# A change to a kernel

A Trainium2 kernel in Tile for eight cores. Each change is traced through the code before it is run; then its result is given, and at the end why.

## The inputs

From the reference program:

~~~python
D_MODEL = 1024
BATCH = 1
SEQ = 2048
DEPTH = 2
GRID_W = 64
CTX_LEN = 256
HEAD_DIM = 64
BLOCK_Q = 128
ROPE_THETA = 10000.0
EPS = 1e-6
NEG_INF = -1e30
A_HEADS = 8
A_KV_HEADS = 2
B_HEADS = 8
NA_ROWS = 8
NA_COLS = 16
C_HEADS = 4
D_HEADS = 8
D_KV_HEADS = 2
D_WINDOW = 128
MIX_EVEN = (A_HEADS + B_HEADS) * HEAD_DIM
MIX_ODD = C_HEADS * 2 * HEAD_DIM + D_HEADS * HEAD_DIM
EVEN_SPLITS = (A_HEADS * HEAD_DIM, A_KV_HEADS * HEAD_DIM, A_KV_HEADS * HEAD_DIM,
               B_HEADS * HEAD_DIM, B_HEADS * HEAD_DIM, B_HEADS * HEAD_DIM, MIX_EVEN)
ODD_SPLITS = (C_HEADS * 2 * HEAD_DIM, C_HEADS * 2 * HEAD_DIM, C_HEADS * 2 * HEAD_DIM,
              D_HEADS * HEAD_DIM, D_KV_HEADS * HEAD_DIM, D_KV_HEADS * HEAD_DIM, MIX_ODD)
IN_EVEN = sum(EVEN_SPLITS)
IN_ODD = sum(ODD_SPLITS)
N_EVEN = (DEPTH + 1) // 2
N_ODD = DEPTH // 2
SCALE = HEAD_DIM ** -0.5
kernel_name = 'hybrid_prefix_dit_block'
_drawn_inputs = setup_float32
def setup_float32(seed: int = 0) -> dict:
    key = jax.random.key(0)
    ks = jax.random.split(key, 17)
    f32 = jnp.float32
    def nrm(k, shape, s):
        return jax.random.normal(k, shape, f32) * s
    return {
        'x': nrm(ks[0], (BATCH, SEQ, D_MODEL), 1.0),
        'c': nrm(ks[1], (BATCH, D_MODEL), 1.0),
        'ctx': nrm(ks[2], (BATCH, CTX_LEN, D_MODEL), 1.0),
        'c_ctx': nrm(ks[3], (D_MODEL,), 1.0),
        'w_mod': nrm(ks[4], (DEPTH, D_MODEL, 3 * D_MODEL), 0.5 * D_MODEL ** -0.5),
        'b_mod': nrm(ks[5], (DEPTH, 3 * D_MODEL), 0.02),
        'w_in_even': nrm(ks[6], (N_EVEN, D_MODEL, IN_EVEN), D_MODEL ** -0.5),
        'w_out_even': nrm(ks[7], (N_EVEN, MIX_EVEN, D_MODEL), MIX_EVEN ** -0.5),
        'a_q_norm': 1.0 + nrm(ks[8], (N_EVEN, HEAD_DIM), 0.02),
        'a_k_norm': 1.0 + nrm(ks[9], (N_EVEN, HEAD_DIM), 0.02),
        'b_rpb': nrm(ks[10], (N_EVEN, B_HEADS, 2 * NA_ROWS - 1, 2 * NA_COLS - 1), 0.1),
        'w_in_odd': nrm(ks[11], (N_ODD, D_MODEL, IN_ODD), D_MODEL ** -0.5),
        'w_out_odd': nrm(ks[12], (N_ODD, MIX_ODD, D_MODEL), MIX_ODD ** -0.5),
        'c_lambda': nrm(ks[13], (N_ODD, 4, HEAD_DIM), 0.1),
        'c_subln': 1.0 + nrm(ks[14], (N_ODD, 2 * HEAD_DIM), 0.02),
        'd_sinks': nrm(ks[15], (N_ODD, D_HEADS), 0.5),
        'final_norm': 1.0 + nrm(ks[16], (D_MODEL,), 0.02),
    }
def setup_float32(seed=0):
    import zlib
    import numpy as np
    out = dict(_drawn_inputs(seed))
    spreads = {}
    factors = {'ctx': 3.459,
     'b_mod': 4.96,
     'a_q_norm': 8.0,
     'a_k_norm': 8.0,
     'b_rpb': 42.059,
     'c_lambda': 8.0,
     'c_subln': 37.469,
     'd_sinks': 64.0,
     'final_norm': 8.107}
    for name, (base, spread) in spreads.items():
        noise = np.random.default_rng([zlib.crc32(name.encode()), seed]).standard_normal(out[name].shape)
        drawn = base * np.exp(spread * noise) if base else spread * noise
        out[name] = jnp.asarray(drawn.astype(out[name].dtype))
    for name, factor in factors.items():
        out[name] = (out[name] * factor).astype(out[name].dtype)
    return out
def setup_inputs():
    return {k: jnp.asarray(v).astype(jnp.bfloat16) for k, v in setup_float32(0).items()}
~~~

## The kernel

This version passes the check below. Parts that the changes do not touch are left out, as marked.

~~~python
import numpy as np
import ml_dtypes
import concourse.bass as bass
from concourse import bass_isa, mybir
from concourse.kernels.custom_comms.mesh import tile_mesh_allgather_device, tile_mesh_alltoall_device
F32, BF = mybir.dt.float32, mybir.dt.bfloat16
AF = mybir.ActivationFunctionType
ALU = mybir.AluOpType
AX = mybir.AxisListType
RG = [list(range(8))]
NT = 288
EPS = 1e-6
# ... lines 13 to 22 left out
RC_MIN, RC_MAX = 1e-30, 1e25
# ... lines 24 to 34 left out
def _tables():
# ... lines 36 to 47 left out
    cst = np.concatenate([ident, blk, np.ones((128, 128)), perm, lo, up], axis=1)
# ... lines 49 to 51 left out
    for vi, (edge, b) in enumerate(var):
        for w, (c0, n) in enumerate(GRP):
            for r in range(4):
                for c in range(c0, c0 + n):
# ... lines 56 to 64 left out
                    ok = okr & (ka >= cs) & (ka < cs + 16)
                    m[ok, vi, GOFF[w] + r * n + (c - c0)] = 0.0
# ... lines 67 to 81 left out
def kernel(tc, ins, outs):
# ... lines 83 to 91 left out
    V, S, G, T = nc.vector, nc.scalar, nc.gpsimd, nc.tensor
    import contextlib
    with contextlib.ExitStack() as st:
        P1 = st.enter_context(tc.sbuf_pool(name="p1", bufs=1))
        PW = st.enter_context(tc.sbuf_pool(name="pw", bufs=1))
        P2 = st.enter_context(tc.sbuf_pool(name="p2", bufs=2))
        PP = st.enter_context(tc.sbuf_pool(name="pp", bufs=3))
# ... lines 99 to 118 left out
        def body(safe):
            pin[0] = False
            def wload(src, c0, n, tag, after=None):
                t = PW.tile([128, 8, n], BF, name=tag + "_w", tag=tag)
# ... lines 123 to 133 left out
            cstT = P1.tile([128, cst_np.shape[1] - 128], BF, name="cstT")
# ... lines 135 to 142 left out
            xc = PW.tile([128, 3, 1024], BF, name="xc", tag="x4")
# ... lines 144 to 149 left out
            for i, nm in enumerate(("a_q_norm", "a_k_norm")):
                nc.sync.dma_start(out=gain[i:i + 1, :].rearrange("o (a b) -> o a b", a=2), in_=dup(ins[nm][0, :]))
            zr = P1.tile([1, 560], BF, name="zr")
            G.memset(zr[:], 0.0)
# ... lines 154 to 162 left out
            G.memset(eps[:], EPS)
            scq = P1.tile([128, 1], F32, name="scq")
            G.memset(scq[0:64, :], 0.125)
            G.memset(scq[64:128, :], 1.0)
            mhalf = P1.tile([128, 8], F32, name="mhalf")
            G.memset(mhalf[:], -0.5)
            S.preload_act_table_set("natural_log_exp_and_others")
            rcs = P1.tile([128, 64], F32, name="rcs")
            G.memset(rcs[:], 1.0)
            shc = P1.tile([128, 1], F32, name="shc")
            G.memset(shc[:], -CD_SHIFT)
# ... lines 174 to 178 left out
            S.activation(out=ce[:], in_=cT[:, 0:16], func=AF.Exp, scale=-1.0)
            V.tensor_scalar(out=ce[:], in0=ce[:], scalar1=1.0, scalar2=None, op0=ALU.add)
# ... lines 181 to 184 left out
            for l in range(2):
                m_ = P1.tile([128, 8, 6], F32, name=f"mods{l}")
                mods.append(m_)
                modv.append(m_[:].rearrange("p r (j v) -> p (r j) v", j=3))
                sc1.append(P1.tile([128, 8, 2], F32, name=f"sc1{l}"))
            modms = [P1.tile([128, 3, 2], F32, name=f"modm{l}") for l in range(2)]
            def modulate(l):
# ... lines 192 to 196 left out
                V.tensor_tensor(out=modm[:], in0=mp[:, 0:6].rearrange("p (j v) -> p j v", j=3),
                                in1=cT[:, 16 + 3 * l:19 + 3 * l].unsqueeze(2).to_broadcast([128, 3, 2]), op=ALU.add)
                tile_mesh_allgather_device(tc, mods[l][:], modm[:].rearrange("p a b -> p (a b)"), "R p f -> S p R f", replica_groups=RG)
            def plus1(l):
                return V.tensor_scalar(out=sc1[l][:], in0=modv[l][:, 8:16], scalar1=1.0, scalar2=None, op0=ALU.add)
# ... lines 202 to 204 left out
            w_aq = wload(we, 0, 512, "x3b", modms[0][0:1, 0, 0:1])
# ... lines 206 to 218 left out
            G.memset(ssx[:], 1.0)
            pj = [PP.tile([128, 1024], BF, name="pj", tag="p") for _ in range(2)]
            S.activation(out=pj[0][:], in_=xin[:, 0, :], func=AF.Square, accum_out=ssx[:, 0:1])
            V.scalar_tensor_tensor(out=pj[1][:], in0=xin[:, 1, :], scalar=1.0, in1=xin[:, 1, :], op0=ALU.mult, op1=ALU.mult, accum_out=ssx[:, 1:2])
            S.activation(out=pj[0][0:32, :], in_=cin, func=AF.Square, accum_out=ssx[0:32, 2:3])
            rsx = P1.tile([128, 3], F32, name="rsx")
            S.activation(out=rsx[:], in_=ssx[:], func=AF.Ln, scale=1.0 / 1024, bias=eps[:])
            S.activation(out=rsx[:], in_=rsx[:], func=AF.Exp, scale=-0.5)
# ... lines 227 to 245 left out
            hc0 = P2.tile([128, 8, 32], F32, name="hc0", tag="rs")
            keep(V.tensor_tensor(out=hc0[:], in0=cp[:, 0:256].rearrange("p (k q) -> p k q", k=8), in1=sc1[0][:, :, 1:2].to_broadcast([128, 8, 32]), op=ALU.mult))
            G.tensor_tensor(out=h0[:, :, 256:NT], in0=hc0[:], in1=modv[0][:, 0:8, 1:2].to_broadcast([128, 8, 32]), op=ALU.add)
            for g in range(4):
# ... lines 250 to 254 left out
                for kk in range(2):
                    k = 2 * g + kk
                    if g % 2:
                        keep(S.activation(out=h0[:, k, 0:256], in_=sp[:, 256 * kk:256 * kk + 256], func=AF.Identity, scale=sc1[0][:, k, 0:1], bias=modv[0][:, k, 0:1]))
                    else:
                        keep(V.tensor_scalar(out=h0[:, k, 0:256], in0=sp[:, 256 * kk:256 * kk + 256], scalar1=sc1[0][:, k, 0:1], scalar2=modv[0][:, k, 0:1], op0=ALU.mult, op1=ALU.add))
# ... lines 261 to 263 left out
            def hmod(u, l):
                h = P1.tile([128, 8, NT], BF, name=f"h{l}", tag="h")
                for k in range(8):
                    if k % 2:
                        S.activation(out=h[:, k, 0:256], in_=u[:, k, 0:256], func=AF.Identity, scale=sc1[l][:, k, 0:1], bias=modv[l][:, k, 0:1])
                    else:
                        V.tensor_scalar(out=h[:, k, 0:256], in0=u[:, k, 0:256], scalar1=sc1[l][:, k, 0:1], scalar2=modv[l][:, k, 0:1], op0=ALU.mult, op1=ALU.add)
                hc = P2.tile([128, 8, 32], F32, name="hc", tag="rs")
                V.tensor_tensor(out=hc[:], in0=u[:, :, 256:NT], in1=sc1[l][:, :, 1:2].to_broadcast([128, 8, 32]), op=ALU.mult)
                V.tensor_tensor(out=h[:, :, 256:NT], in0=hc[:], in1=modv[l][:, 0:8, 1:2].to_broadcast([128, 8, 32]), op=ALU.add)
                return h
            def sqk(src, k):
                sq = P2.tile([128, NT], BF, name="sq", tag="sq")
                if k % 2:
                    S.activation(out=sq[:], in_=src[:, k, :], func=AF.Square)
# ... lines 279 to 288 left out
            def normrope(pss, g, e=G):
                R = range(len(pss))
                qg = [P2.tile([128, NT], BF, name="qg", tag="qn") for _ in R]
                sq = [P2.tile([128, NT], BF, name="sqn", tag="sq") for _ in R]
                for i in R:
                    S.activation(out=sq[i][:], in_=pss[i], func=AF.Square)
                    S.activation(out=qg[i][:], in_=pss[i], func=AF.Copy, scale=gq[:, g:g + 1])
                ss, rt = [a_tile() for _ in R], [a_tile() for _ in R]
                for i in R:
                    mm(ss[i][:, 0:NT], blk, sq[i][:], True, True)
                    mm(rt[i][:, 0:NT], perm, qg[i][:], True, True)
                rs = [P2.tile([128, NT], F32, name="rsn", tag="rs") for _ in R]
                t1 = [P2.tile([128, NT], F32, name="t1", tag="t1") for _ in R]
                t2 = [P2.tile([128, NT], F32, name="t2", tag="t2") for _ in R]
                for i in R:
                    S.activation(out=rs[i][:], in_=ss[i][:, 0:NT], func=AF.Ln, scale=1.0 / 64, bias=eps[:])
                    e.tensor_tensor(out=t1[i][:], in0=qg[i][:], in1=rope[:, 0, :], op=ALU.mult)
                    V.tensor_tensor(out=t2[i][:], in0=rt[i][:, 0:NT], in1=rope[:, 1, :], op=ALU.mult)
                for i in R:
                    S.activation(out=rs[i][:], in_=rs[i][:], func=AF.Exp, scale=-0.5)
                for i in R:
                    V.tensor_tensor(out=t2[i][:], in0=t1[i][:], in1=t2[i][:], op=ALU.add)
                return list(zip(t2, rs))
            aA = P1.tile([128, UA], BF, name="aA", tag="aA")
            G.memset(aA[:, 0:576], 0.0)
            G.memset(aA[64:65, 0:288], 1.0)
            G.memset(aA[0:1, 288:576], 1.0)
            G.memset(aA[:, 576:UA], 1.0)
            qr = P1.tile([128, 4, NT], BF, name="qr", tag="qr")
            qaug = P1.tile([128, 8, NT], BF, name="qaug", tag="qaug")
            G.memset(qaug[:], 0.0)
# ... lines 320 to 326 left out
            rps.append(jb_tile())
# ... lines 328 to 337 left out
            w_bv = wload(we, 1792, 512, "x3a", aA[0:1, 0:1])
# ... lines 339 to 343 left out
            w_z0 = wload(we, 2304, 1024, "x2", aA[0:1, 0:1])
# ... lines 345 to 348 left out
            tile_mesh_allgather_device(tc, rA[:], aA[:], "R p f -> S p R f", replica_groups=RG)
# ... lines 350 to 352 left out
            for j2 in range(2):
# ... lines 354 to 356 left out
                qps.append(ps)
            def qpair(j2):
# ... lines 359 to 362 left out
                G.tensor_copy(out=qaug[0:64, c:c + 2, :], in_=qr[0:64, c:c + 2, :])
                G.tensor_copy(out=qaug[64:128, 4 + c:6 + c, :], in_=qr[64:128, c:c + 2, :])
            mxn = P1.tile([128, 2, 4, 2], BF, name="mxn")
            def smax(heads, folded=()):
# ... lines 367 to 371 left out
                def fold(qt, o, i):
                    queue.append((qt, lambda: V.tensor_tensor(out=o, in0=o, in1=i, op=ALU.max)))
                def chunk(hh, qt, ch, mx, wd):
                    n = 512 if ch < 4 else 256
                    pss = [a_tile(), a_tile()]
                    for s in range(2):
                        r = slice(64 * s, 64 * s + 64)
# ... lines 379 to 382 left out
                        mm(pss[s][:, 0:n], qr[r, hh, 128 * qt:128 * qt + 128], kk, True, True)
                    for s in range(2):
                        if wd is None:
                            V.reduce_max(out=mx[:, s, ch:ch + 1], in_=pss[s][:, 0:n], axis=AX.X)
                        else:
                            S.copy(out=wd[:, ch, s, :], in_=pss[s][:, 0:n])
                def rows(hh):
                    rp = a_tile()
                    for qt in range(2):
                        mm(rp[64:65, 128 * qt:128 * qt + 128], mxn[:, 0, hh, qt:qt + 1], ident, qt == 0, True)
                        mm(rp[0:1, 128 * qt:128 * qt + 128], mxn[:, 1, hh, qt:qt + 1], ident, qt == 0, True)
                    V.tensor_copy(out=qaug[64:65, hh, 0:256], in_=rp[64:65, 0:256])
                    V.tensor_copy(out=qaug[0:1, 4 + hh, 0:256], in_=rp[0:1, 0:256])
                for hh in heads:
                    mxs = [P2.tile([128, 2, 5], F32, name=f"mx{t}", tag=f"mx{t}") for t in range(2)]
                    if hh in folded and wide is None:
                        wide = PW.tile([128, 2, 4, 2, 512], BF, name="wide", tag="x1")
                    for qt in range(2):
                        for ch in range(5):
                            wd = wide[:, qt] if hh in folded and ch < 4 else None
                            if wd is not None and ch == 0:
                                while any(t == qt for t, _ in queue):
                                    pop(1)
                            chunk(hh, qt, ch, mxs[qt], wd)
                            pop(2)
                            if wd is not None and ch in (1, 3):
                                fold(qt, wd[:, ch - 1], wd[:, ch])
                            if wd is not None and ch == 3:
                                w = wd[:, 0]
                                fold(qt, w, wd[:, 2])
                                for e in (256, 128):
                                    fold(qt, w[:, :, 0:e], w[:, :, e:2 * e])
                                queue.append((qt, lambda w=w, m=mxs[qt]: V.tensor_reduce(out=m[:, :, 3], in_=w[:, :, 0:128], axis=AX.X, op=ALU.max)))
                            yield
# ... lines 417 to 421 left out
                        def fin(mv=mxs[qt][:, :, 3:5] if hh in folded else mxs[qt][:], o=mxn[:, :, hh, qt]):
                            V.tensor_reduce(out=o, in_=mv, axis=AX.X, op=ALU.max, negate=True)
                        queue.append((3, fin))
                    late = hh
                pop(len(queue))
                yield
                rows(late)
                yield
            def chain(*gens):
                for g in gens:
                    yield from g
            def both(*gens):
                gens = list(gens)
                while gens:
                    for g in list(gens):
                        try:
                            yield next(g)
                        except StopIteration:
                            gens.remove(g)
            def weave(main, side, ratio):
                due = 0.0
                for _ in main:
                    due += ratio
                    while due >= 1.0:
                        due -= 1.0
                        next(side, None)
# ... lines 448 to 450 left out
            aB = P1.tile([128, 8, UB], BF, name="aB", tag="r2")
            G.memset(aB[:, :, 288:UB], 1.0)
            tB = P1.tile([128, 8, NT], BF, name="tB", tag="r1")
            n2b = P1.tile([16, 1], F32, name="n2b")
            h0w = P1.tile([128, 8, 3, 128], BF, name="h0w", tag="r4")
            rB = PW.tile([128, 8, UB], BF, name="rB", tag="x4")
            qs = None
            def bproj():
# ... lines 459 to 461 left out
                for h in range(0, 8, 2):
                    ps = s_tile()
                    for u in range(2):
                        proj2(w_bqk, 64 * (h + u), 512 + 64 * (h + u), h0, NT, ps[:, 512 * u:512 * u + 512])
                        yield
                    S.activation(out=tB[:, h:h + 2, :], in_=ps[:].rearrange("p (u e) -> p u e", u=2)[:, :, 0:NT], func=AF.Copy, scale=scq[:])
            def bproj2():
# ... lines 469 to 473 left out
                for w in range(3):
# ... lines 475 to 477 left out
                    yield
# ... lines 479 to 483 left out
                tile_mesh_alltoall_device(tc, rB[:], aB[:], "R p S f -> S p R f", replica_groups=RG)
# ... lines 485 to 489 left out
                yield
            def zgate(wz, h, n, z, mk=s_tile, w=512, order=(0, 2, 4, 6)):
                for m in order:
                    ps = mk()
                    for u in range(2):
                        proj(lambda k: wz[:, k, 128 * (m + u):128 * (m + u) + 128], lambda k: h[:, k, 0:n], n, ps[:, w * u:w * u + n], w == 512 or u == 0)
                        yield
                    pv = ps[:, 0:2 * w].rearrange("p (u e) -> p u e", u=2)[:, :, 0:n]
                    th = P2.tile([128, 2, NT], BF, name="th", tag="th")
                    S.activation(out=th[:, :, 0:n], in_=pv, func=AF.Tanh, scale=0.5)
                    V.scalar_tensor_tensor(out=z[:, m:m + 2, 0:n], in0=th[:, :, 0:n], scalar=1.0, in1=pv, op0=ALU.add, op1=ALU.mult)
# ... lines 501 to 505 left out
            yB = P1.tile([128, 8, NT], BF, name="yB", tag="r4")
            def onorm(acc, n, on, dup, col=None):
                rc = P2.tile([128, 6], F32, name="rc", tag="rc") if col is None else rcs[:, col:col + n]
# ... lines 509 to 514 left out
            def bprep():
                Kh[0], Qh[1] = qs[0:64], qs[64:128]
                G.tensor_copy(out=kxB[64:128], in_=rB[64:128, :, 384:416])
                G.tensor_copy(out=kxB[0:64], in_=qs[0:64, :, 384:416])
                tps = []
                for g in range(2):
                    vct = P2.tile([64, 4, 32], BF, name="vct", tag="vct")
                    G.tensor_copy(out=vct[:], in_=rB[0:64, 4 * g:4 * g + 4, 611:643])
                    tps.append(vct)
                yield
# ... lines 525 to 528 left out
                yield
            G.memset(vcB[:], 1.0)
# ... lines 531 to 533 left out
            class BStep:
                def __init__(self, p, j):
                    self.p, self.j = p, j
                    self.blocks = []
                    for u in range(2):
# ... lines 539 to 541 left out
                        lst = [("k", b, v0 + z) for z, b in enumerate(kb)] + [("x", 0, 0), ("x", 1, 0)]
                        self.blocks.append(lst[2 * j:2 * j + 2])
                    self.last = j == 2
                def psum(self):
# ... lines 546 to 552 left out
                    for z in range(2):
                        for w, (c0, m) in enumerate(GRP):
# ... lines 555 to 564 left out
                def stage(self, sp, sc):
                    for u in range(2):
                        n = 256 * len(self.blocks[u])
                        if n < 512:
                            G.memset(sc[:, 512 * u + n:512 * u + 512], -30000.0)
# ... lines 570 to 582 left out
                def values(self):
# ... lines 584 to 595 left out
                    return self.last
                def normalise(self):
                    self.on = PW.tile([128, 6, 2, 64], BF, name="onB", tag=("x3a", "x3b")[self.p % 2])
                    onorm(bacc[self.p][:, 0:390].rearrange("p (w e) -> p w e", w=6), 6, self.on[:], True, 6 * self.p)
                def gate(self):
# ... lines 601 to 603 left out
                    for w, (c0, n) in enumerate(GRP):
# ... lines 605 to 608 left out
            class BCtxStep:
# ... lines 610 to 614 left out
                def stage(self, sp, sc):
                    G.memset(sc[:, 512:1024], -30000.0)
# ... lines 617 to 628 left out
                def normalise(self):
                    self.on = P2.tile([128, 2, 2, 64], BF, name="onc", tag="on")
                    onorm(self.acc[:, 0:130].rearrange("p (w e) -> p w e", w=2), 2, self.on[:], True, 24)
                def gate(self):
# ... lines 633 to 636 left out
                    tile_mesh_alltoall_device(tc, yB[:], sB[:], "R p S f -> S p R f", replica_groups=RG)
            vcA = P1.tile([128, 2, 2, 65], BF, name="vcA")
            G.memset(vcA[:], 1.0)
# ... lines 640 to 642 left out
            def aprep():
                vcts = []
                for g in range(2):
                    vct = P2.tile([128, 4, 32], BF, name="vctA", tag="vctA")
                    V.tensor_copy(out=vct[:], in_=rA[:, 4 * g:4 * g + 4, 836:868])
                    vcts.append(vct)
# ... lines 649 to 651 left out
                yield
# ... lines 653 to 656 left out
                yield
# ... lines 658 to 667 left out
            class AStep:
# ... lines 669 to 685 left out
                def normalise(self):
                    acc4 = aacc[self.s, self.h0][:, 0:260].rearrange("p (i e) -> p i e", i=4)
                    on = self.on = P2.tile([128, 2, 2, 64], BF, name="onA", tag="on")
                    rc = P2.tile([128, 6], F32, name="rc", tag="rc")
# ... lines 690 to 692 left out
                def gate(self):
                    tp = jb_tile()
                    for qt in range(2):
                        tr(tp[:, 128 * qt:128 * qt + 128], self.on[:, qt].rearrange("p h d -> p (h d)"), ident)
                    m = (4 * self.s + self.h0) // 2
                    V.scalar_tensor_tensor(out=yT[:, m, 0:256], in0=tp[:, 0:256], scalar=0.5, in1=zT[:, m, 0:256], op0=ALU.mult, op1=ALU.mult)
            def acmax():
                mcx = P1.tile([128, 2], BF, name="mcx")
                for s in range(2):
                    r = slice(64 * s, 64 * s + 64)
                    pss = a_tile()
                    mm(pss[:, 0:256], qcx[r].rearrange("p a b -> p (a b)"), rA[r, :, 288 * s + 256:288 * s + 288], True, True)
                    V.tensor_reduce(out=mcx[:, s:s + 1], in_=pss[:, 0:256], axis=AX.X, op=ALU.max, negate=True)
                yield
# ... lines 707 to 711 left out
                yield
            class ACtxStep:
# ... lines 714 to 726 left out
                def normalise(self):
                    self.on = P2.tile([128, 2, 2, 64], BF, name="ona", tag="on")
                    onorm(self.acc[:, 0:130].rearrange("p (w e) -> p w e", w=2), 2, self.on[:], True)
                def gate(self):
# ... lines 731 to 733 left out
                    for s in range(2):
                        for par in range(2):
                            r = slice(64 * par, 64 * par + 64)
                            tv = tp[r, 128 * s:128 * s + 128].rearrange("p (t b q) -> p t b q", t=2, b=2)[:, :, par, :]
                            V.scalar_tensor_tensor(out=yT[r, 2 * s:2 * s + 2, 256:288], in0=tv, scalar=0.5, in1=zT[r, 2 * s:2 * s + 2, 256:288], op0=ALU.mult, op1=ALU.mult)
            def pipeline(steps, due, side=(), rate=0.0, lag=2):
                N, i, c = len(steps), 0, 0.0
                while i < N + lag or any(j >= i for j in due):
                    if i < N:
                        steps[i].scores()
                    for f in due.pop(i, []):
                        f()
                    c += rate
                    while c >= 1.0:
                        c -= 1.0
                        next(side, None)
                    if lag <= i < N + lag:
                        st_ = steps[i - lag]
                        if st_.values():
                            st_.normalise()
                            due.setdefault(i + 3, []).append(st_.gate)
                            if getattr(st_, "then", None):
                                st_.then(i, due)
                    i += 1
            def exact(groups, tags):
                for steps in groups:
                    w = PW.tile([128, 2, 1024], F32, name="wide", tag=tags[0])
                    mx_ = PW.tile([128, 1024], F32, name="rowmax", tag=tags[1])
                    sc, red = w[:, 0, :], w[:, 1, :]
                    for st_ in steps:
                        st_.stage(st_.psum(), sc)
                        G.partition_all_reduce(red, sc, 128, bass_isa.ReduceOp.max)
                        if st_ is steps[0]:
# ... lines 767 to 777 left out
                    else:
# ... lines 779 to 783 left out
                        steps[-1].sink = P2.tile([1, 1024], BF, name="sink", tag="rs")
                        S.activation(out=steps[-1].sink[:], in_=red[0:1, :], func=AF.Exp)
                    for st_ in steps:
                        st_.stage(st_.psum(), sc)
                        V.tensor_tensor(out=sc, in0=sc, in1=mx_[:], op=ALU.subtract)
                        st_.pt = PP.tile([128, 1024], BF, name="pts", tag="p")
                        S.activation(out=st_.pt[:], in_=sc, func=AF.Exp)
                        if st_.values():
                            st_.normalise()
                            st_.gate()
            bp = bproj()
            qpair(0)
            next(bp), next(bp)
            qpair(1)
            for vi, b in enumerate((0, 1, 2, 1, 2, 0, 1)):
                for w, (c0, n) in enumerate(GRP):
# ... lines 800 to 803 left out
                    tc.keep_in_program_order(G.tensor_tensor(out=o, in0=src, in1=o, op=ALU.add))
            next(bp), next(bp)
            side = chain(aprep(), smax((0, 1, 2, 3), (1, 2)), acmax())
            zg, pb = zgate(w_z0, h0, NT, zT), bprep()
            weave(chain(bp, bproj2(), (next(zg) for _ in range(5)), pb, zg), side, 1.7)
            V.tensor_reduce(out=shb[:], in_=rpl[:], axis=AX.X, op=ALU.max, negate=True)
# ... lines 810 to 814 left out
            if safe:
                later, bs = [bs[3 * p:3 * p + 3] for p in range(5)], []
            for i, st_ in enumerate(steps):
                mix.append(st_)
                if i % 3 and bs:
                    mix.append(bs.pop(0))
# ... lines 821 to 823 left out
            exact(later, ("x1", "x2"))
            order.__exit__(None, None, None)
            dgs = P1.tile([128, 8, 128], BF, name="dgs", tag="r0")
            for m in range(8):
                G.tensor_scalar(out=dgs[:, m, :], in0=ident, scalar1=modv[1][:, 16 + m, 0:1], scalar2=None, op0=ALU.mult)
# ... lines 829 to 831 left out
            w_ckv = wload(wo, 512, 1024, "x2")
            w_dq = wload(wo, 1536, 512, "x3a", yB[0:1, 0, 0:1])
            w_cq = wload(wo, 0, 512, "x3b", yB[0:1, 0, 0:1])
            w_z1 = wload(wo, 2304, 1024, "x4", yB[0:1, 0, 0:1])
            for par in range(2):
                r = slice(64 * par, 64 * par + 64)
# ... lines 838 to 840 left out
            for m2 in range(4):
                for u in range(2):
# ... lines 843 to 845 left out
                    for v, (a, b) in enumerate(((0, 256), (256, NT))):
                        V.scalar_tensor_tensor(out=x1T[:, m, a:b], in0=ps[:, a:b], scalar=modv[0][:, 16 + m, v:v + 1], in1=xT[:, m, a:b], op0=ALU.mult, op1=ALU.add)
                    sq = sqk(x1T, m)
                    mm(ssn[:, 0:NT], ones, sq[:], m == 0, m == 7)
            rs1 = P2.tile([128, NT], F32, name="rs1", tag="rs")
            S.activation(out=rs1[:], in_=ssn[:, 0:NT], func=AF.Ln, scale=1.0 / 1024, bias=eps[:])
            rsb1 = P2.tile([128, NT], BF, name="rsb1", tag="rsb")
            S.activation(out=rsb1[:], in_=rs1[:], func=AF.Exp, scale=-0.5)
# ... lines 854 to 863 left out
            def rope1(ps, n, scl, dst):
                qn = P2.tile([128, NT], BF, name="qn", tag="qn")
                S.activation(out=qn[:, 0:n], in_=ps, func=AF.Copy, scale=scl)
                rt = a_tile()
                mm(rt[:, 0:n], perm, qn[:, 0:n], True, True)
                t1 = P2.tile([128, NT], BF, name="t1b", tag="t1")
                V.tensor_tensor(out=t1[:, 0:n], in0=qn[:, 0:n], in1=ropeb[:, 0, 0:n], op=ALU.mult)
                t2 = P2.tile([128, NT], BF, name="t2b", tag="t2")
                V.tensor_tensor(out=t2[:, 0:n], in0=rt[:, 0:n], in1=rope[:, 1, 0:n], op=ALU.mult)
                V.tensor_tensor(out=dst, in0=t1[:, 0:n], in1=t2[:, 0:n], op=ALU.add)
            ropeb = P1.tile([128, 1, NT], BF, name="ropeb")
            G.tensor_copy(out=ropeb[:, 0, :], in_=rope[:, 0, :])
            aD = P1.tile([128, UC], BF, name="aD")
            G.memset(aD[:, 288:UC], 1.0)
            aCt = P1.tile([128, 4, UC], BF, name="aCt", tag="tabs")
            aC = [aCt[:, h] for h in range(4)]
            rD = P1.tile([128, 8, UC], BF, name="rD", tag="r4")
            rC = [P1.tile([128, 8, UC], BF, name=f"rC{h}", tag=f"r{h}") for h in range(4)]
            for h in range(4):
                G.memset(aC[h][:, 288:UC], 1.0)
# ... lines 884 to 887 left out
            for t in range(2):
# ... lines 889 to 891 left out
                pvs.append(ps[:, o:o + 512])
# ... lines 893 to 897 left out
            tile_mesh_allgather_device(tc, rD[:], aD[:], "R p f -> S p R f", replica_groups=RG)
            for t in range(2):
                S.copy(out=aCt[:, :, 288 + 129 * t:288 + 129 * t + 128], in_=pvs[t].rearrange("p (h d) -> p h d", h=4))
            for h in range(4):
# ... lines 902 to 906 left out
                tile_mesh_allgather_device(tc, rC[h][:], aC[h], "R p f -> S p R f", replica_groups=RG)
            late = tc.keep_in_program_order
            fnb = P1.tile([128, 1024], BF, name="fnb", tag="aA")
            nc.sync.dma_start(out=fnb[:], in_=ins["final_norm"][:].partition_broadcast(128))
# ... lines 911 to 919 left out
            late(V.reduce_sum(out=ls[:], in_=lp[:], axis=AX.X))
            late(S.activation(out=ls[:], in_=ls[:], func=AF.Exp))
            lam = P1.tile([128, 1], F32, name="lam")
            late(V.scalar_tensor_tensor(out=lam[:], in0=ls[:, 0:1], scalar=LAM0, in1=ls[:, 1:2], op0=ALU.add, op1=ALU.subtract))
            skb = P1.tile([128, 8], BF, name="skb")
            nc.sync.dma_start(out=skb[:], in_=ins["d_sinks"][0, :].partition_broadcast(128))
            skm = P1.tile([128, 8], F32, name="skm")
            late(V.tensor_scalar(out=skm[:], in0=skb[:], scalar1=CD_SHIFT, scalar2=60.0, op0=ALU.subtract, op1=ALU.min))
            ske = P1.tile([128, 8], F32, name="ske")
            late(S.activation(out=ske[:], in_=skm[:], func=AF.Exp))
            skf = P1.tile([128, 8], F32, name="skf")
            late(V.tensor_scalar(out=skf[:], in0=skb[:], scalar1=60.0 + CD_SHIFT, scalar2=60.0 + CD_SHIFT, op0=ALU.max, op1=ALU.subtract))
            late(S.activation(out=skf[:], in_=skf[:], func=AF.Exp, scale=-1.0))
            edg = P1.tile([128, 2], F32, name="edg")
            nc.sync.dma_start(out=edg[:], in_=edge_d[bass.ds(pid, 1), :].rearrange("o e -> (o e)").partition_broadcast(128))
            mke = P1.tile([128, 2, 128], BF, name="mke")
            late(V.tensor_scalar(out=mke[:, 0, :], in0=trilo, scalar1=edg[:, 0:1], scalar2=None, op0=ALU.mult))
            late(V.tensor_scalar(out=mke[:, 1, :], in0=triup, scalar1=edg[:, 1:2], scalar2=None, op0=ALU.mult))
            x1n = P1.tile([128, 2, 1024], BF, name="x1n", tag="s0")
            for t in range(2):
                for k4 in range(2):
                    tp = jb_tile()
                    for k in range(4):
                        tr(tp[:, 128 * k:128 * k + 128], x1T[:, 4 * k4 + k, 128 * t:128 * t + 128], ident)
                    V.tensor_copy(out=x1n[:, t, 512 * k4:512 * k4 + 512], in_=tp[:, 0:512])
            wog = w_o1
            for k in range(8):
                V.tensor_tensor(out=wog[:, k, :], in0=w_o1[:, k, :], in1=gb[:], op=ALU.mult)
            qd = P1.tile([128, 4, 256], BF, name="qd", tag="qr")
            qc = P1.tile([128, 4, 256], BF, name="qc")
            for j in range(4):
                ps = s_tile()
                proj2(w_dq, 64 * j, 256 + 64 * j, h1, 256, ps[:, 0:512])
                proj(lambda k: w_cq[:, k, 128 * j:128 * j + 128], lambda k: h1[:, k, 0:256], 256, ps[:, 512:768])
                rope1(ps[:, 0:256], 256, 0.125, qd[:, j, :])
                rope1(ps[:, 512:768], 256, 0.125, qc[:, j, :])
            zT1 = P1.tile([128, 8, NT], BF, name="zT1", tag="zT")
            zg = zgate(w_z1, h1, 256, zT1, a_tile, 256, (4, 6, 0, 2))
            kD = P1.tile([128, 4, 128], BF, name="kD")
            vD = P1.tile([128, 6, 130], BF, name="vD")
            prv = nc.vector.snap((pidv + 7) % 8)
            nxt = nc.vector.snap((pidv + 1) % 8)
            V.tensor_copy(out=kD[:, 0, :], in_=rD[:, bass.ds(prv, 1), 128:256].squeeze(1))
            V.tensor_copy(out=kD[:, 1:3, :], in_=aD[:, 0:256].rearrange("p (t q) -> p t q", t=2))
            V.tensor_copy(out=kD[:, 3, :], in_=rD[:, bass.ds(nxt, 1), 0:128].squeeze(1))
            V.tensor_copy(out=vD[:, 0, :], in_=rD[:, bass.ds(prv, 1), 418:548].squeeze(1))
            V.tensor_copy(out=vD[:, 1:3, :], in_=aD[:, 288:548].rearrange("p (t q) -> p t q", t=2))
            V.tensor_copy(out=vD[:, 3, :], in_=rD[:, bass.ds(nxt, 1), 288:418].squeeze(1))
            kxD = P1.tile([128, 8, 32], BF, name="kxD")
            V.tensor_copy(out=kxD[:], in_=rD[:, :, 256:288])
            G.memset(vD[:, 4:6, :], 1.0)
            for g in range(2):
                tp = jb_tile()
                vct = P2.tile([128, 4, 32], BF, name="vctD", tag="vctA")
                V.tensor_copy(out=vct[:], in_=rD[:, 4 * g:4 * g + 4, 548:580])
                tr(tp[:, 0:128], vct[:].rearrange("p a b -> p (a b)"), ident)
                V.tensor_copy(out=vD[:, 4 + g, :].rearrange("p (s e) -> p s e", s=2)[:, :, 0:64], in_=tp[:, 0:128].rearrange("p (s d) -> p s d", s=2))
            yT1 = P1.tile([128, 8, NT], BF, name="yT1", tag="yT")
            vcC = P1.tile([128, 4, 2, 129], BF, name="vcC")
            G.memset(vcC[:], 1.0)
# ... lines 980 to 986 stand in the diff
                for g in range(2):
                    tp = jb_tile()
                    vct = P2.tile([128, 4, 32], BF, name="vctC", tag="vctA")
                    V.tensor_copy(out=vct[:], in_=rC[h][:, 4 * g:4 * g + 4, 546:578])
                    tr(tp[:, 0:128], vct[:].rearrange("p a b -> p (a b)"), ident)
                    V.tensor_copy(out=vcC[:, h, g, 0:128], in_=tp[:, 0:128])
            class DStep:
                def __init__(self, b, z):
                    self.b, self.z = b, z
                def psum(self):
                    b, z = self.b, self.z
                    sp = s_tile()
                    for s in range(2):
                        r = slice(64 * s, 64 * s + 64)
                        kk = kD[r, b + z, :] if z < 3 else kxD[r, 4 * (z - 3):4 * (z - 3) + 4, :].rearrange("p a b -> p (a b)")
                        mm(sp[:, 512 * s:512 * s + 512], kk, qd[r, :, 128 * b:128 * b + 128], True, True)
                    return sp
                def mask(self):
                    if self.z == 0:
                        return mke[:, 0, :] if self.b == 0 else trilo
                    return mke[:, 1, :] if self.b == 1 else triup
                def stage(self, sp, sc):
                    V.tensor_copy(out=sc[:], in_=sp[:])
                    if self.z in (0, 2):
                        mk = P2.tile([128, 128], F32, name="mkn", tag="dg")
                        V.tensor_scalar(out=mk[:], in0=self.mask(), scalar1=1.0, scalar2=30000.0, op0=ALU.subtract, op1=ALU.mult)
                        sv = sc.rearrange("p (h q) -> p h q", h=8)
                        V.tensor_tensor(out=sv, in0=sv, in1=mk[:].unsqueeze(1).to_broadcast([128, 8, 128]), op=ALU.add)
                fold = None
                def scores(self):
                    sp = self.psum()
                    self.pt = pt = PP.tile([128, 1024], BF, name="ptd", tag="p")
                    S.activation(out=pt[:], in_=sp[:], func=AF.Exp, bias=shc[:])
                    if self.z in (0, 2):
                        pv = pt[:].rearrange("p (h q) -> p h q", h=8)
                        V.tensor_tensor(out=pv, in0=pv, in1=self.mask().unsqueeze(1).to_broadcast([128, 8, 128]), op=ALU.mult)
                def values(self):
                    b, z = self.b, self.z
                    if z == 0:
                        dacc[b] = [c_tile(), c_tile()]
                    for s in range(2):
                        for i in range(4):
                            vv = vD[:, (b + z) if z < 3 else (z + 1), 65 * s:65 * s + 65]
                            mm(dacc[b][s][:, 65 * i:65 * i + 65], self.pt[:, 512 * s + 128 * i:512 * s + 128 * i + 128], vv, z == 0 and i == 0, z == 4 and not safe)
                    if safe and z == 4:
                        for h in range(8):
                            mm(dacc[b][h // 4][:, 65 * (h % 4) + 64:65 * (h % 4) + 65], self.sink[0:1, 128 * h:128 * h + 128], ones[0:1, 0:1], False, True)
                    return z == 4
                def normalise(self):
                    on = self.on = P2.tile([128, 8, 64], BF, name="onD", tag="on")
                    for s in range(2):
                        av = dacc[self.b][s][:, 0:260].rearrange("p (i e) -> p i e", i=4)
                        sl = slice(4 * s, 4 * s + 4)
                        c = 26 + 8 * self.b + 4 * s
                        rc = rcs[:, c:c + 4]
                        if safe:
                            V.reciprocal(out=rc, in_=av[:, :, 64])
                            rf = rc
                        else:
                            V.tensor_tensor(out=rc, in0=av[:, :, 64], in1=skf[:, sl], op=ALU.mult)
                            V.tensor_tensor(out=rc, in0=rc, in1=ske[:, sl], op=ALU.add)
                            V.reciprocal(out=rc, in_=rc)
                            rf_ = P2.tile([128, 4], F32, name="rcd", tag="rcd")
# ... lines 1050 to 1055 left out
                    for m in range(4):
                        tr(tp[:, 128 * m:128 * m + 128], self.on[:, 2 * m:2 * m + 2, :].rearrange("p h d -> p (h d)"), ident)
                    V.scalar_tensor_tensor(out=yT1[:, 4:8, 128 * b:128 * b + 128], in0=tp[:, 0:512].rearrange("p (m q) -> p m q", m=4), scalar=0.5, in1=zT1[:, 4:8, 128 * b:128 * b + 128], op0=ALU.mult, op1=ALU.mult)
            class CStep:
                def __init__(self, qt, h, k0):
                    self.qt, self.h, self.k0, self.nk = qt, h, k0, min(4, 18 - k0)
                def psum(self):
                    h, qt = self.h, self.qt
                    sp = s_tile()
                    for kk in range(self.nk):
                        kt = self.k0 + kk
                        for m in range(2):
                            r = slice(64 * m, 64 * m + 64)
                            kv_ = rC[h][r, kt // 2, 128 * (kt % 2):128 * (kt % 2) + 128] if kt < 16 else kxC[r, h, 128 * (kt - 16):128 * (kt - 16) + 128]
                            mm(sp[:, 512 * m + 128 * kk:512 * m + 128 * kk + 128], kv_, qc[r, h, 128 * qt:128 * qt + 128], kk == 0, True)
                    return sp
                def stage(self, sp, sc):
                    n = 128 * self.nk
                    sv, pv = sc.rearrange("p (m e) -> p m e", m=2), sp[:].rearrange("p (m e) -> p m e", m=2)
                    if n < 512:
                        G.memset(sv[:, :, n:512], -30000.0)
                    V.tensor_copy(out=sv[:, :, 0:n], in_=pv[:, :, 0:n])
                fold = (2, 4, 128)
                def scores(self):
                    sp = self.psum()
                    self.pt = pt = PP.tile([128, 1024], BF, name="ptc", tag="p")
                    n = 128 * self.nk
                    S.activation(out=pt[:].rearrange("p (m e) -> p m e", m=2)[:, :, 0:n], in_=sp[:].rearrange("p (m e) -> p m e", m=2)[:, :, 0:n], func=AF.Exp, bias=shc[:])
                def values(self):
                    h = self.h
                    if self.k0 == 0:
                        cacc[self.qt, h] = c_tile()
                    acc = cacc[self.qt, h]
                    for kk in range(self.nk):
                        kt = self.k0 + kk
                        vv = rC[h][:, kt // 2, 288 + 129 * (kt % 2):288 + 129 * (kt % 2) + 129] if kt < 16 else vcC[:, h, kt - 16, :]
                        for m in range(2):
                            mm(acc[:, 129 * m:129 * m + 129], self.pt[:, 512 * m + 128 * kk:512 * m + 128 * kk + 128], vv, kt == 0 and m == 0, kt == 17)
                    return self.k0 == 16
                def normalise(self):
                    acc = cacc[self.qt, self.h]
                    rr = P2.tile([128, 1], F32, name="rr", tag="rr")
                    c = 42 + 8 * self.qt + 2 * self.h
                    V.reciprocal(out=rcs[:, c:c + 2], in_=acc[:, 0:258].rearrange("p (m e) -> p m e", m=2)[:, :, 128])
                    V.tensor_scalar(out=rr[:], in0=rcs[:, c + 1:c + 2], scalar1=lam[:], scalar2=None, op0=ALU.mult)
                    yc = P2.tile([128, 128], F32, name="yc", tag="yc")
                    o1 = P2.tile([128, 128], F32, name="o1", tag="o1")
                    ssq = P2.tile([128, 1], F32, name="ssq", tag="ssq")
                    V.tensor_scalar(out=o1[:], in0=acc[:, 129:257], scalar1=rr[:], scalar2=None, op0=ALU.mult)
                    V.scalar_tensor_tensor(out=yc[:], in0=acc[:, 0:128], scalar=rcs[:, c:c + 1], in1=o1[:], op0=ALU.mult, op1=ALU.subtract)
                    V.scalar_tensor_tensor(out=o1[:], in0=yc[:], scalar=1.0 / 128, in1=yc[:], op0=ALU.mult, op1=ALU.mult, accum_out=ssq[:])
                    V.tensor_scalar(out=ssq[:], in0=ssq[:], scalar1=EPS, scalar2=None, op0=ALU.add)
                    G.tensor_tensor(out=ssq[:], in0=ssq[:], in1=mhalf[:, 0:1], op=ALU.pow)
                    yn = self.yn = P2.tile([128, 128], BF, name="yn", tag="yn")
                    V.tensor_scalar(out=yn[:], in0=yc[:], scalar1=ssq[:], scalar2=None, op0=ALU.mult)
                def gate(self):
                    h, qt = self.h, self.qt
                    tp = jb_tile()
# ... lines 1114 to 1148 stand in the diff
            steps += [CStep(qt, h, k0) for qt in range(2) for h in range(4) for k0 in range(0, 18, 4)]
# ... lines 1150 to 1161 stand in the diff
                    due[f][0]()
                exact([steps[0:5], steps[5:10]], ("x3a", "x3b"))
                for t in range(2):
                    exact([steps[10 + 20 * t + 5 * h:15 + 20 * t + 5 * h] for h in range(4)], ("x3a", "x3b"))
                    drain(fin[t])
            else:
                pin[0] = True
                pipeline(steps, due, zg, 1.0)
                pin[0] = False
            for g_ in fin:
                drain(g_)
# ... lines 1173 to 1179 stand in the diff
            V.tensor_copy(out=fi[:], in_=fp[0:1, 0:1])
            return nc.values_load(fi[0:1, 0:1], min_val=0, max_val=128)
        flag = body(False)
        with tc.If(flag > 0):
            body(True)
~~~

## The check

Each version is built for the chip and then run in the instruction-level simulator with its race detector on. The run must end, and the outputs must be finite and agree with the reference within bounds. A version can fail by a data race, a semaphore race, a deadlock, NaN or inf, wrong values, a read of memory that it has not written, or a refusal by the build. The simulator fills memory that was never written with NaN and refuses most reads of bytes that still belong to an earlier tile. Tile gives a tile its slot at its first write; tiles of one tag take their slots in the order in which the code first writes them, while other ready work may be reordered; a deadlock over slots is found when the kernel is built.

## Change 1, to the kernel above

~~~diff
--- before.py
+++ after.py
@@ -980,7 +980,8 @@
             kxC = PW.tile([128, 4, 256], BF, name="kxC", tag="wc")
             fo = P1.tile([128, 2, 1026], BF, name="fo", tag="qaug")
             G.memset(fo[:, 1, 1024:1026], 0.0)
-            fr = [PW.tile([128, 8, 1024 + 2 * t], BF, name=f"fr{t}", tag=("x2", "x4")[t]) for t in range(2)]
+            fr = [[PW.tile([128, 8, 1024], BF, name="fr0", tag="x2")],
+                  [PW.tile([128, 8, 512], BF, name="fr1a", tag="x4"), P1.tile([128, 8, 514], BF, name="fr1b", tag="r4")]]
             ov = out[0].rearrange("(r t p) d -> t p r d", r=8, t=2)
             def cprep(h):
                 V.tensor_copy(out=kxC[:, h, :].rearrange("p (a b) -> p a b", a=8), in_=rC[h][:, :, 256:288])
@@ -1114,35 +1115,41 @@
                     tr(tp[:, 0:128], self.yn[:], ident)
                     V.scalar_tensor_tensor(out=yT1[:, h, 128 * qt:128 * qt + 128], in0=tp[:, 0:128], scalar=sublc[:], in1=zT1[:, h, 128 * qt:128 * qt + 128], op0=ALU.mult, op1=ALU.mult)
             def finish(t):
-                x2 = PW.tile([128, 1024], F32, name="x2", tag=("x3a", "x3b")[t])
+                x2w = PW.tile([128, 2, 1024], F32, name="x2", tag=("x3a", "x3b")[t])
+                x2, x2f = x2w[:, 0], x2w[:, 1].rearrange("p (n e) -> p n e", n=2)
                 sq2 = P2.tile([128, 2], F32, name="sq2", tag="sq2")
                 junk = P2.tile([128, 512], BF, name="junk", tag="rs")
-                if t == 1 and not safe:
-                    ok = P2.tile([128, 2], F32, name="ok", tag="ok")
-                    V.tensor_reduce(out=ok[:, 0:1], in_=rcs[:], axis=AX.X, op=ALU.min)
-                    V.tensor_reduce(out=ok[:, 1:2], in_=rcs[:], axis=AX.X, op=ALU.max)
-                    V.tensor_scalar(out=ok[:, 0:1], in0=ok[:, 0:1], scalar1=RC_MIN, scalar2=None, op0=ALU.is_ge)
-                    V.tensor_scalar(out=ok[:, 1:2], in0=ok[:, 1:2], scalar1=RC_MAX, scalar2=None, op0=ALU.is_le)
-                    V.tensor_tensor(out=ok[:, 0:1], in0=ok[:, 0:1], in1=ok[:, 1:2], op=ALU.mult)
-                    V.tensor_scalar(out=fo[:, 1, 1024:1025], in0=ok[:, 0:1], scalar1=-1.0, scalar2=1.0, op0=ALU.mult, op1=ALU.add)
                 ps = [a_tile(), a_tile()]
                 for k in (4, 5, 6, 7, 0, 1, 2, 3):
+                    if k == 3 and t == 1 and not safe:
+                        ok = P2.tile([128, 2], F32, name="ok", tag="ok")
+                        V.tensor_reduce(out=ok[:, 0:1], in_=rcs[:], axis=AX.X, op=ALU.min)
+                        V.tensor_reduce(out=ok[:, 1:2], in_=rcs[:], axis=AX.X, op=ALU.max)
+                        V.tensor_scalar(out=ok[:, 0:1], in0=ok[:, 0:1], scalar1=RC_MIN, scalar2=None, op0=ALU.is_ge)
+                        V.tensor_scalar(out=ok[:, 1:2], in0=ok[:, 1:2], scalar1=RC_MAX, scalar2=None, op0=ALU.is_le)
+                        V.tensor_tensor(out=ok[:, 0:1], in0=ok[:, 0:1], in1=ok[:, 1:2], op=ALU.mult)
+                        V.tensor_scalar(out=fo[:, 1, 1024:1025], in0=ok[:, 0:1], scalar1=-1.0, scalar2=1.0, op0=ALU.mult, op1=ALU.add)
                     for n in range(2):
                         mm(ps[n][:, 0:512], yT1[:, k, 128 * t:128 * t + 128], wog[:, k, 512 * n:512 * n + 512], k == 4, k == 3)
-                    if k in (5, 7, 1):
-                        yield
-                    if k == 2:
+                    if k != 3:
                         yield
                 for n in range(2):
-                    V.tensor_tensor(out=x2[:, 512 * n:512 * n + 512], in0=ps[n][:, 0:512], in1=x1n[:, t, 512 * n:512 * n + 512], op=ALU.add)
-                    S.activation(out=junk[:], in_=x2[:, 512 * n:512 * n + 512], func=AF.Square, accum_out=sq2[:, n:n + 1])
+                    c = slice(512 * n, 512 * n + 512)
+                    V.tensor_tensor(out=x2[:, c], in0=ps[n][:, 0:512], in1=x1n[:, t, c], op=ALU.add)
+                    S.activation(out=junk[:], in_=x2[:, c], func=AF.Square, scale=1.0 / 32, accum_out=sq2[:, n:n + 1])
+                for n in range(2):
+                    c = slice(512 * n, 512 * n + 512)
+                    (G, V)[n].tensor_tensor(out=x2f[:, n], in0=x2[:, c], in1=fnb[:, c], op=ALU.mult)
                 r2 = P2.tile([128, 1], F32, name="r2", tag="r2")
-                V.tensor_tensor(out=r2[:], in0=sq2[:, 0:1], in1=sq2[:, 1:2], op=ALU.add)
-                V.tensor_scalar(out=r2[:], in0=r2[:], scalar1=1.0 / 1024, scalar2=EPS, op0=ALU.mult, op1=ALU.add)
+                V.tensor_scalar(out=r2[:], in0=sq2[:, 0:1], scalar1=sq2[:, 1:2], scalar2=EPS, op0=ALU.add, op1=ALU.add)
                 G.tensor_tensor(out=r2[:], in0=r2[:], in1=mhalf[:, 0:1], op=ALU.pow)
-                V.scalar_tensor_tensor(out=fo[:, t, 0:1024], in0=x2[:], scalar=r2[:], in1=fnb[:], op0=ALU.mult, op1=ALU.mult)
-                tile_mesh_allgather_device(tc, fr[t][:], fo[:, t, 0:1024 + 2 * t], "R p f -> S p R f", replica_groups=RG)
-                nc.sync.dma_start(out=ov[t], in_=fr[t][:, :, 0:1024])
+                V.tensor_scalar(out=fo[:, t, 0:512], in0=x2f[:, 0], scalar1=r2[:], scalar2=None, op0=ALU.mult)
+                S.activation(out=fo[:, t, 512:1024], in_=x2f[:, 1], func=AF.Copy, scale=r2[:])
+                for j, f in enumerate(fr[t]):
+                    w = f.shape[2]
+                    tile_mesh_allgather_device(tc, f[:], fo[:, t, 512 * j:512 * j + w], "R p f -> S p R f", replica_groups=RG)
+                    e = min(1024, 512 * j + w)
+                    nc.sync.dma_start(out=ov[t][:, :, 512 * j:e], in_=f[:, :, 0:e - 512 * j])
                 yield
             dacc, cacc = {}, {}
             steps = [DStep(b, z) for b in range(2) for z in range(5)]
@@ -1150,12 +1157,16 @@
             due = {11 + 5 * h: [lambda h=h: cprep(h)] for h in range(4)}
             fin = [finish(t) for t in range(2)]
             def then(i, due, t):
-                for j in range(4):
-                    due.setdefault(i + 1 + j, []).append(lambda: next(fin[t], None))
-                due.setdefault(i + 5, []).append(lambda: next(fin[t], None))
+                for j in range(5):
+                    due.setdefault(i + min(j + 1, 4), []).extend([lambda: next(fin[t], None)] * (1, 1, 2, 3, 1)[j])
+            for j, i in enumerate((46, 47, 48, 49, 50, 51)):
+                due.setdefault(i, []).append(lambda: next(fin[1], None))
+            def last(i, due):
+                due.setdefault(i + 1, []).append(lambda: next(fin[1], None))
+                due[i + 3].append(lambda: next(fin[1], None))
             for st_ in steps:
                 if isinstance(st_, CStep) and st_.h == 3 and st_.k0 == 16:
-                    st_.then = lambda i, due, t=st_.qt: then(i, due, t)
+                    st_.then = last if st_.qt else lambda i, due: then(i, due, 0)
             if safe:
                 drain(zg)
                 for f in sorted(due):
@@ -1173,7 +1184,7 @@
             if safe:
                 return None
             fl = P2.tile([128, 1], BF, name="fl", tag="fl")
-            V.reduce_max(out=fl[:], in_=fr[1][:, :, 1024], axis=AX.X)
+            V.reduce_max(out=fl[:], in_=fr[1][1][:, :, 512], axis=AX.X)
             fp = a_tile()
             mm(fp[0:1, 0:1], fl[:], ones[:, 0:1], True, True)
             fi = P2.tile([1, 1], mybir.dt.int32, name="fi", tag="fi")
~~~

### Trace

1. Hunks in the diff's order.
- Hunk 1: `fr` becomes nested lists. `fr0` stays on PW tag x2. `fr1a` [128,8,512] goes on PW tag x4 and `fr1b` [128,8,514] on P1 tag r4.
- Hunk 2, `finish`: `x2w` doubles to [128,2,1024] F32 on x3a/x3b. The `ok` block moves to k == 3. There is a yield after every k except 3. The multiply by `fnb` moves ahead of the norm factor and is split over G and V. The scaling is split over V and S. One or two gathers and DMAs follow per t.
- Hunk 3: `then` serves t = 0 only, with new slots. Keys 46 to 51 of `due` get `next(fin[1])`, and `last` adds two more.
- Hunk 4: the flag is read from `fr[1][1][:, :, 512]`.

2. Sizes in bytes per partition.
- `x2w` is 2·1024·4 = 8192. `w_dq` on x3a is 8·512·2 = 8192, so the slot does not grow.
- `fr1a` is 8192, against 16384 for `w_z1` on x4.
- `fr1b` is 8·514·2 = 8224. `rD` on r4 reads up to column 580, so it holds at least 8·580·2 = 9280.

No tag grows.

3. Does `fr1b` on r4 land on live data? The order of first writes there is `h0w`, `yB`, `rD`, `fr1b`. The readers of `rD` are the copies into `kD`, `vD`, `kxD` and `vctD`. All are emitted before the steps, and Tile makes the new tile wait for them. On x4, `w_z1` is read last by the zgate. The closing lines are the copies themselves, for example `V.tensor_copy(out=kxD[:], in_=rD[:, :, 256:288])`.

4. Gather indices.
- t = 0: w = 1024, the source is `fo[:,0,0:1024]`, and e = 1024.
- t = 1, j = 0: w = 512, the source is 0:512, and the output columns are 0:512.
- t = 1, j = 1: w = 514, the source is 512:1026, e = min(1024, 1026) = 1024, and the DMA takes `f[:,:,0:512]`.

The flag at column 1024 of `fo` lands at 1024 − 512 = 512, which is where `fr[1][1][:, :, 512]` reads. Column 1025 comes from the memset.

5. Arithmetic. Square with `scale=1.0 / 32` gives x²/1024, so sq2[0] + sq2[1] + EPS is the old mean plus EPS. `scalar1` is a [P,1] fp32 operand and `scalar2` an immediate. The Trainium skill (VectorE: DVE Perf Modes) gives a scalar operand as either kind, and its page on scalar operands says an immediate is fp32 whatever the other scalar's dtype. The G product reads `x2w` and `fnb`, both SBUF. S takes `r2` as a pointer scale with Copy, and each half of `x2f` is written before its reader. The values agree with the old formula.

6. Fast body, t = 0. The last step of qt 0 is step 29, whose values come at i = 31, and the gate is put at 34. `then` gives one next at 32, one at 33, two at 34 (after the gate), and 3 + 1 at 35: eight in all. That makes k = 4, 5 | 6, 7 | 0, 1, 2, then k = 3 and the tail. `yT1[:,3]` was written by the gate at 34, so k = 3 reads written data.

7. Fast body, t = 1. The gates of heads 0, 1, 2 and 3 fall at 39, 44, 49 and 54. The nexts at 46 to 51 emit k = 4, 5, 6, 7, 0, 1; the one at 52 emits k = 2; the one at 54, appended after the gate, emits k = 3. Each k is past its gate. The `ok` block runs at 54, after the last `rcs` write at 51. `due[i + 3]` exists because the gate was put there first. The loop goes on to 54 through its `any(j >= i ...)` clause. This body is ordered.

8. PSUM in the fast body: `finish(1)` holds two a_tiles from 46 to 54, beside one c_tile at 47 and jb_tiles at 49 and 54. The definitions of these helpers are left out. The old `finish(0)` held its pair over a c_tile and a gate's jb_tile as well, but that alone does not settle the longer hold. No certain fault shows here.

9. What does the safe body do with the new `due` entries? They are added outside any test of `safe`:
`for j, i in enumerate((46, 47, 48, 49, 50, 51)):`
`due.setdefault(i, []).append(lambda: next(fin[1], None))`
The safe branch then runs
`for f in sorted(due):` / `due[f][0]()`
Before the change the keys were 11, 16, 21 and 26, all cprep. Now there are ten keys. After the four cpreps, the loop calls `next(fin[1])` six times, before either `exact` call.

10. Those six calls by hand, with t = 1 and safe true. The first takes two a_tiles and emits k = 4: `mm(ps[n][:, 0:512], yT1[:, 4, 128:256], wog...)`. The next five emit k = 5, 6, 7, 0, 1. Who has written `yT1` in this body? Columns 4:8 are written by the D gate, and 0:4 by `CStep.gate`. Both are called only inside `exact`, which follows the loop. `yT1` is a new tile of tag "yT" in this body, and no printed line fills it beforehand. So twelve matmuls read a tile that has had no write and, since a slot is given at the first write, no slot of its own. The bytes on that tag belong to an earlier tile.

11. Does `flag` hide this? The safe body is traced in every build, inside `tc.If(flag > 0)`, so the unwritten read exists there whatever the flag's value. If the simulator also takes the branch, the accumulated t = 1 result lacks the real yT1 for six of eight k.

12. A second effect of the same calls: `finish(1)` keeps both PSUM tiles open over all of `exact`. `drain(fin[0])` needs two more a_tiles, and the t = 1 `exact` needs x3a back from `finish(0)`, while k = 2 and 3 of `finish(1)` come after that. If tag a has few slots, this is a slot cycle. The count is in the lines left out.

13. Weighing. The fast body is consistent. The safe body has a certain fault: matmuls on `yT1` ahead of every write to it. It is met as the instructions are traced, before any scheduling of slots. A slot deadlock, from the PSUM hold, is the next candidate. The forecast is failure as a read of memory that was never written.

Verdict before the run: it reads memory that it has not written, or goes out of bounds (chance of passing: 6 in 100).

### Result

The version passed the check.

## Why change 1 passed

A near version was refused by the build:

~~~text
ValueError: Not enough space for pool "pp" with 6 kb per partition, max_allocated=0 in MemoryType.SB. There was 3 kb per partition left
Pool allocated at kernel.py:98
~~~

From that version to this one:

~~~diff
--- before.py
+++ after.py
@@ -1116,6 +1116,6 @@
                     V.scalar_tensor_tensor(out=yT1[:, h, 128 * qt:128 * qt + 128], in0=tp[:, 0:128], scalar=sublc[:], in1=zT1[:, h, 128 * qt:128 * qt + 128], op0=ALU.mult, op1=ALU.mult)
             def finish(t):
-                x2 = PW.tile([128, 1024], F32, name="x2", tag=("x3a", "x3b")[t])
-                x2f = P2.tile([128, 2, 512], BF, name="x2f", tag="x2f")
+                x2w = PW.tile([128, 2, 1024], F32, name="x2", tag=("x3a", "x3b")[t])
+                x2, x2f = x2w[:, 0], x2w[:, 1].rearrange("p (n e) -> p n e", n=2)
                 sq2 = P2.tile([128, 2], F32, name="sq2", tag="sq2")
                 junk = P2.tile([128, 512], BF, name="junk", tag="rs")
~~~

The tightest place is space. In the near version `x2f` was its own tile, `P2.tile([128, 2, 512], BF, name="x2f", tag="x2f")`: 2·512·2 = 2048 bytes, twice because P2 has `bufs=2`, so 4 KB. Pool "pp" holds three [128,1024] BF tiles, 3·2048 = 6 KB. The message says that 3 kb was left.

The passing line puts `x2f` in the second half of `x2w`, 2·1024·4 = 8192 bytes on x3a/x3b. `w_dq` and `w_cq` already make those slots 8·512·2 = 8192, so they do not grow, and the 4 KB comes back: about 7 KB against 6. The deciding rule, from the message and Tile's sizing of a tag to its largest tile, is that a new tag costs its size times `bufs`.

The fast body is ordered. The gates fall at 39, 44, 49 and 54, and `due[i + 3].append` puts k = 3 behind the last one.

The safe body does call `finish(1)` early. It was built, since the build went through, but its arm, `with tc.If(flag > 0)`, was likely not entered: had it run, the unwritten-read check or the values should have failed. No run of that arm is shown, and by the code its result would be wrong for t = 1.

On a chip. No chip run of this version is shown, and a pass in the simulator leaves that open.

The trace in hindsight. Step 11 went wrong in what it drew from a true sentence: "the unwritten read exists there whatever the flag's value" holds for the traced code, but not for what the check sees. With it, step 13's "as the instructions are traced" assumed without a supporting line that the build itself finds such a read. The check as stated has the simulator fill and refuse memory, so an arm that is not entered is not checked for it. `flag` is above 0 only where `rcs` leaves RC_MIN to RC_MAX, and `with tc.If(flag > 0):` was printed. Step 13 went from the fault in the code to a failed check without asking whether the arm runs.

Steps 9 and 10 read the code correctly: `due[f][0]()` makes six early calls, twelve matmuls on an unwritten `yT1`. That defect is in the passing version, in the fallback only.

Step 12's slot cycle is not in it, since the build went through. Step 2 closed the space risk the near version failed on, though it did not set it against a separate P2 tile.

To carry over. When a change adds entries to a schedule shared by a main body and a fallback under a runtime `If`, trace both, then ask whether the check's inputs enter the fallback before calling a data fault there certain. When it adds a temporary, compare a new tag's size times `bufs` with spare room in an existing slot.
